# A change to a kernel

A Trainium2 kernel in raw Bass. Each change is traced through the code before it is run; then its result is given, and at the end why.

## The inputs

From the reference program:

~~~python
D_MODEL = 1024
BATCH = 1
SEQ = 1024
DEPTH = 2
DEC_BATCH = 8
DEC_SEQ = 1
PAST_LEN = 1024
PAGE_SIZE = 128
N_MIXERS = 2
N_ATTN_LAYERS = (DEPTH + N_MIXERS - 1) // N_MIXERS
N_RET_LAYERS = DEPTH // N_MIXERS
ATTN_HEAD_DIM = 64
ATTN_HEADS = D_MODEL // ATTN_HEAD_DIM
ATTN_KV_HEADS = 4
WINDOW = 128
ROPE_THETA = 10000.0
RET_KEY_DIM = 256
RET_HEADS = D_MODEL // RET_KEY_DIM
RET_VALUE_DIM = 2 * RET_KEY_DIM
RET_CHUNK = 128
D_FF = 256 * ((8 * D_MODEL // 3 + 255) // 256)
CONV_WIDTH = 3
LN_EPS = 1e-5
GN_EPS = 1e-5
DEEPNORM_ALPHA = (2.0 * DEPTH) ** 0.25
DEEPNORM_BETA = (8.0 * DEPTH) ** -0.25
kernel_name = 'swa_sink_retention_convffn_step'
_drawn_inputs = setup_inputs
def setup_inputs(seed: int = 0) -> dict:
    key = jax.random.key(seed)
    ks = jax.random.split(key, 20)
    def nrm(k, shape, scale):
        return jax.random.normal(k, shape, jnp.float32) * scale
    qkv_dim = (ATTN_HEADS + 2 * ATTN_KV_HEADS) * ATTN_HEAD_DIM
    ret_in_dim = 2 * RET_HEADS * RET_KEY_DIM + 2 * RET_HEADS * RET_VALUE_DIM
    return {
        'x_prompt': nrm(ks[0], (BATCH, SEQ, D_MODEL), 1.0),
        'x_sample': nrm(ks[1], (DEC_BATCH, DEC_SEQ, D_MODEL), 1.0),
        'cache_k_win': nrm(ks[2], (N_ATTN_LAYERS, DEC_BATCH, WINDOW, ATTN_KV_HEADS, ATTN_HEAD_DIM), 1.0),
        'cache_v_win': nrm(ks[3], (N_ATTN_LAYERS, DEC_BATCH, WINDOW, ATTN_KV_HEADS, ATTN_HEAD_DIM), 1.0),
        'state_ret': nrm(ks[4], (N_RET_LAYERS, DEC_BATCH, RET_HEADS, RET_KEY_DIM, RET_VALUE_DIM), 0.1),
        'state_conv': nrm(ks[5], (DEPTH, DEC_BATCH, CONV_WIDTH - 1, D_FF), 1.0),
        'attn_w_qkv': nrm(ks[6], (N_ATTN_LAYERS, D_MODEL, qkv_dim), D_MODEL ** -0.5),
        'attn_sinks': nrm(ks[7], (N_ATTN_LAYERS, ATTN_HEADS), 0.5),
        'attn_w_o': nrm(ks[8], (N_ATTN_LAYERS, ATTN_HEADS * ATTN_HEAD_DIM, D_MODEL), DEEPNORM_BETA * (ATTN_HEADS * ATTN_HEAD_DIM) ** -0.5),
        'ret_w_in': nrm(ks[9], (N_RET_LAYERS, D_MODEL, ret_in_dim), D_MODEL ** -0.5),
        'ret_w_o': nrm(ks[10], (N_RET_LAYERS, RET_HEADS * RET_VALUE_DIM, D_MODEL), DEEPNORM_BETA * (RET_HEADS * RET_VALUE_DIM) ** -0.5),
        'ffn_w_in': nrm(ks[11], (DEPTH, D_MODEL, 2 * D_FF), D_MODEL ** -0.5),
        'ffn_conv_w': nrm(ks[12], (DEPTH, CONV_WIDTH, D_FF), CONV_WIDTH ** -0.5),
        'ffn_conv_b': nrm(ks[13], (DEPTH, D_FF), 0.02),
        'ffn_w_out': nrm(ks[14], (DEPTH, D_FF, D_MODEL), DEEPNORM_BETA * D_FF ** -0.5),
        'ln_mix_g': 1.0 + nrm(ks[15], (DEPTH, D_MODEL), 0.02),
        'ln_mix_b': nrm(ks[16], (DEPTH, D_MODEL), 0.02),
        'ln_ffn_g': 1.0 + nrm(ks[17], (DEPTH, D_MODEL), 0.02),
        'ln_ffn_b': nrm(ks[18], (DEPTH, D_MODEL), 0.02),
    }
def setup_inputs(seed=0):
    import zlib
    import numpy as np
    out = dict(_drawn_inputs(seed))
    spreads = {}
    factors = {'attn_sinks': 46.471, 'ffn_conv_b': 8.0}
    for name, (base, spread) in spreads.items():
        noise = np.random.default_rng([zlib.crc32(name.encode()), seed]).standard_normal(out[name].shape)
        drawn = base * np.exp(spread * noise) if base else spread * noise
        out[name] = __import__('jax').numpy.asarray(drawn.astype(out[name].dtype))
    for name, factor in factors.items():
        out[name] = (out[name] * factor).astype(out[name].dtype)
    return out
~~~

## The kernel

This version passes the check below. Parts that the changes do not touch are left out, as marked.

~~~python
import numpy as np
import concourse.bass as bass
from concourse import mybir
from contextlib import ExitStack
F32 = mybir.dt.float32
F32R = mybir.dt.float32r
ALU = mybir.AluOpType
ACT = mybir.ActivationFunctionType
AXX = mybir.AxisListType.X
P = 128
D = 1024
SEQ = 1024
NS = 8
TOK = SEQ + NS
KT = D // P
NCH = 3
CH = TOK // NCH
# ... lines 18 to 25 left out
FF = 2816
FT = FF // P
NBLK = FT // 2
ALPHA = (2.0 * 2) ** 0.25
# ... lines 30 to 42 left out
AHEAD = 5
# ... lines 44 to 55 left out
J_RO = J_RIN + 12 * RH * NCH
J_FFN1 = J_RO + 8 * DOWN_J
def ended(s):
# ... lines 59 to 61 left out
    if s < S_RIN or s >= S_FFN1:
        j0, r = (J_FFN0, s - S_FFN0) if s < S_RIN else (J_FFN1, s - S_FFN1)
        if r < 4:
            return j0 + NCH * (r + 1)
        b, q = divmod(r - 4, 6)
        if b == NBLK - 1:
            return j0 + FFN_J
        return j0 + UP_J + b * (UP_J + DOWN_J) + (NCH * (q + 1) if q < 4 else UP_J + DOWN_J)
    if s < S_RO:
        return J_RIN + NCH * (s - S_RIN + 1)
# ... lines 72 to 82 stand in the diff
    "r_": ("in_ head_in qkvg0 qkvg1 turned q_hi q_lo k_hi k_lo v_hi v_lo gate inner inner_d inner_hi inner_lo out_ "
             "stats small root gated scaled back back_c o_out kv state s_hi s_lo s_out "
             "x_in x_turned x_rows x_mask st_in0 st_in1 decay spread outer x_o x_stats x_small x_root x_gated x_back x_backc "
# ... lines 86 to 92 stand in the diff
    with ctx:
        def sb(name, shape, dt=F32, c=ctx):
            return c.enter_context(nc.sbuf_tensor(name, shape, dt))
        sems = {p + n: ctx.enter_context(nc.semaphore(p + n)) for p, names in SEMS.items() for n in names}
        def sem(name):
            return sems[name]
        raw = sb("raw", [P, RAW, SLAB])
        wh = sb("wh", [P, RING, SLAB], F32R)
        wl = sb("wl", [P, RING, SLAB], F32R)
        xh = sb("xh", [P, KT, TOK], F32R)
# ... lines 103 to 108 stand in the diff
        lo_done = sem("lo_done")
        jobs = sem("jobs")
        def plus(i, per, base):
            return base if per == 0 else i * per + base
        def count(i, per, base):
            return plus(i, per, ONE + base)
        def load_slab(sp, s, i=0, n=0):
            if s >= 2:
                sp.wait_ge(lo_done, count(i, n, s - 1))
            src = A["w"][s] if n == 0 else A["w"][bass.ds(i * n + s, 1)].rearrange("a p n -> p (a n)")
            sp.dma_start(raw[:, raw_slot(s), :], src).then_inc(raw_in[raw_slot(s)], 16)
        def split_hi(act, s, i=0, n=0):
            if s >= N_SLABS or (isinstance(i, int) and s + i * n >= N_SLABS):
                return
            act.wait_ge(raw_in[raw_slot(s)], count(i, 16 * (raw_use(s + n) - raw_use(s)), 16 * raw_use(s)))
            if s >= AHEAD:
                act.wait_ge(jobs, count(i, ended(s - AHEAD + n) - ended(s - AHEAD), ended(s - AHEAD)))
            act.activation(wh[:, slot(s), :], raw[:, raw_slot(s), :], ACT.Copy).then_inc(hi_done, 1)
        def split_lo(dve, s, i=0, n=0):
            if s >= N_SLABS or (isinstance(i, int) and s + i * n >= N_SLABS):
                return
            dve.wait_ge(hi_done, count(i, n, s + 1))
            dve.tensor_tensor(wl[:, slot(s), :], raw[:, raw_slot(s), :], wh[:, slot(s), :].bitcast(F32),
                              ALU.subtract).then_inc(lo_done, 1)
        def columns(c):
            return slice(c * CH, (c + 1) * CH)
        def accumulate(pe, out, terms):
            n = len(terms)
            for k, (ah, al, bh, bl) in enumerate(terms):
                pe.matmul(out, ah, bh, start=(k == 0), stop=False)
                pe.matmul(out, ah, bl, start=False, stop=False)
                mm = pe.matmul(out, al, bh, start=False, stop=(k == n - 1))
            return mm
        def up_job(pe, out, s, c):
            def tile(w, k):
                return w[:, slot(s), k * P:(k + 1) * P]
            return accumulate(pe, out, [(tile(wh, k), tile(wl, k), xh[:, k, columns(c)], xl[:, k, columns(c)])
                                        for k in range(KT)])
        def down_job(pe, out, s, ft, c, mh, ml):
            def tile(w, k):
# ... lines 149 to 155 stand in the diff
        x_y = sem("x_y")
        with nc.Block() as block:
            def set_one(eng, n):
                for name in list(sems)[n::5]:
                    eng.sem_inc(sems[name], ONE)
            @block.sync
            def _(sp):
                set_one(sp, 0)
            @block.scalar
            def _(act):
                set_one(act, 1)
            @block.vector
            def _(dve):
                set_one(dve, 2)
            @block.tensor
            def _(pe):
                set_one(pe, 3)
            @block.gpsimd
            def _(pool):
                set_one(pool, 4)
        with nc.Block() as block:
            @block.sync
            def _(sp):
                for s in range(AHEAD):
# ... lines 180 to 201 stand in the diff
        conv_ffn(nc, A, locals(), 0)
        layer_norm(nc, A, locals(), 0, "ffn", True)
        retention_in(nc, A, locals())
        retention_core(nc, A, locals())
        retention_out(nc, A, locals())
        layer_norm(nc, A, locals(), 1, "mix", True)
        conv_ffn(nc, A, locals(), 1)
        layer_norm(nc, A, locals(), 1, "ffn", False)
def attention(nc, A, env):
    ctx, sem, bank, plus, count = env["ctx"], env["sem"], env["bank"], env["plus"], env["count"]
    xh, xl, y, wh, wl, ident = (env[n] for n in ("xh", "xl", "y", "wh", "wl", "ident"))
    jobs, lo_done = env["jobs"], env["lo_done"]
    load_slab, split_hi, split_lo = env["load_slab"], env["split_hi"], env["split_lo"]
    columns, accumulate, down_job = env["columns"], env["accumulate"], env["down_job"]
    S = {n: sem("a_" + n) for n in SEMS["a_"]}
    KR, VR = 3, 6
    with ExitStack() as c:
        def sb(name, shape, dt=F32):
            return c.enter_context(nc.sbuf_tensor("a_" + name, shape, dt))
# ... lines 221 to 228 left out
        qk = sb("qk", [P, 2, 384])
# ... lines 230 to 244 left out
        sq = sb("sq", [P, 3, NS])
# ... lines 246 to 249 left out
        sp_ = sb("sp", [32, W + 1])
# ... lines 251 to 254 left out
        def down_bank(q):
            return bank[q % 2 if q < 2 * KT else (0, 1, 3, 4)[q % 4]][:, 0:CH]
        with nc.Block() as block:
            @block.sync
            def _(sp):
                for n, t in (("cosT", cosT), ("sinT", sinT), ("mask", mask), ("sinkb", sinkb), ("sinkc", sinkc), ("same", same)):
                    sp.dma_start(t[tuple([slice(None)] * len(t.shape))], A[n]).then_inc(S["table_in"], 16)
                with sp.Fori(0, NG) as g:
                    sp.wait_ge(S["s_o"], ONE + g)
                    kcg = A["kcache"][bass.ds(g, 1)].rearrange("a d b k -> d (a b) k")
                    sp.dma_start(kc[0:HD, :, :], kcg).then_inc(S["cache_in"], 16)
                    sp.dma_start(kc[HD:P, :, :], kcg).then_inc(S["cache_in"], 16)
                    vcg = A["vcache"][bass.ds(g, 1)].rearrange("a k b d -> k (a b) d")
                    sp.dma_start(vc[:, :, 0, :], vcg).then_inc(S["cache_in"], 16)
                    sp.dma_start(vc[:, :, 1, :], vcg).then_inc(S["cache_in"], 16)
                    for j in range(ATT_S):
                        load_slab(sp, AHEAD + j, g, ATT_S)
                sp.dma_start(A["kwin_s"][:, 0:W - 1, :, :], A["kcache_rows"][:, 1:W, :, :]).then_inc(S["win_out"], 16)
                sp.dma_start(A["vwin_s"][:, 0:W - 1, :, :], A["vcache_rows"][:, 1:W, :, :]).then_inc(S["win_out"], 16)
# ... lines 274 to 280 stand in the diff
                        if b == 0:
                            pe.wait_ge(lo_done, count(g, ATT_S, 3))
                            pe.wait_ge(S["yadd"], count(g, DOWN_J, 0))
                        if b >= 2:
                            pe.wait_ge(S["v_free"], count(g, NB, b - 1))
                        o = bank[b % 2][0:m, 0:384].rearrange("m (a n) -> m a n", a=3)
                        terms = []
                        for k in range(KT):
                            t = slice(b * W, b * W + m)
                            kk = slice(k * P, (k + 1) * P)
                            terms.append((xh[:, k, t], xl[:, k, t], wh[:, 0:3, kk], wl[:, 0:3, kk]))
                        accumulate(pe, o, terms).then_inc(jobs, 1)
                    def turn(b):
                        m = P if b < NB else NS
                        pe.wait_ge(S["qk"], count(g, 2 * (NB + 1), 2 * b + 2))
                        if b >= 1:
                            pe.wait_ge(S["t_lo"], count(g, 2 * NB + 1, 2 * b))
                        pe.sem_inc(S["passed"], 1)
                        for j in range(3):
                            t = pe.transpose(bank[2][:, j * P:j * P + m], qk[0:m, b % 2, j * P:(j + 1) * P],
                                             ident[0:m, 0:m])
                        t.then_inc(S["back"], 1)
                    def scores(b):
# ... lines 304 to 308 left out
                        for h in range(GH):
                            r = slice(HD * (h % 2), HD * (h % 2) + HD)
                            q = slice(W * (h // 2), W * (h // 2) + W)
                            for k0, at, n in pieces:
                                o = bank[3 + h % 2][:, (h // 2) * 256 + at:(h // 2) * 256 + at + n]
                                mm = accumulate(pe, o, [(qh[r, q], ql[r, q], kh[r, k0:k0 + n], kl[r, k0:k0 + n])])
                        mm.then_inc(S["score"], 1)
                    def turn_probs(b):
# ... lines 317 to 319 left out
                        for t in range(0 if b else 1, 2):
                            for h in range(GH):
                                mm = pe.transpose(bank[5 + t][:, h * W:(h + 1) * W], prob[:, h, t * W:(t + 1) * W],
                                                  ident[:, :])
                        mm.then_inc(S["pt"], 1)
                    def values(b):
# ... lines 326 to 332 left out
                        accumulate(pe, bank[7][:, :], terms).then_inc(S["heads"], 1)
                    def sample_scores():
                        pe.wait_ge(S["t_lo"], count(g, 2 * NB + 1, 2 * NB + 1))
                        pe.wait_ge(S["shifted"], count(g, GH * NB, GH * NB))
                        pe.wait_ge(S["cache_in"], count(g, 64, 64))
                        for b in range(NS):
                            for h in range(2):
                                r = slice(HD * h, HD * h + HD)
                                pe.matmul(bank[3 + h][:, b * 4 + h:b * 4 + 4:2], kc[r, b, :], sq[r, 0:2, b],
                                          start=True, stop=True)
                        for b in range(NS):
                            for h in range(2):
                                r = slice(HD * h, HD * h + HD)
                                mm = pe.matmul(bank[3 + h][0:1, 32 + b * 4 + h:32 + b * 4 + 4:2], sq[r, 2, b:b + 1],
                                               sq[r, 0:2, b], start=True, stop=True)
                        mm.then_inc(S["s_sc"], 1)
                    def sample_turn():
                        pe.wait_ge(S["s_scc"], ONE + 4 * g + 4)
                        pe.sem_inc(S["passed"], 1)
                        pe.transpose(bank[2][0:32, 0:W], ss[:, :], ident[:, :])
# ... lines 353 to 358 stand in the diff
                        pe.sem_inc(S["passed"], 1)
                        pe.transpose(bank[5][:, 0:32], sp_[:, 0:W], ident[0:32, 0:32])
                        pe.matmul(bank[6][0:NS, 0:32], same[:, :], dg[:, :], start=True, stop=True).then_inc(S["s_pt"], 1)
                    def sample_values():
                        pe.wait_ge(S["s_ptc"], ONE + 2 * g + 2)
                        for b in range(NS):
                            o = bank[2][:, b * 4:b * 4 + 4]
                            pe.matmul(o, vc[:, b, :, :], spt[:, b * 4:b * 4 + 4], start=True, stop=False)
                            mm = pe.matmul(o, vs2[:, :, :], pn[:, b * 4:b * 4 + 4], start=False, stop=True)
                        mm.then_inc(S["s_o"], 1)
                    def down(q0, q1):
                        for q in range(q0, q1):
                            ch, ft = divmod(q, KT)
                            if q == 0:
                                pe.wait_ge(lo_done, count(g, ATT_S, ATT_S))
                            if ft == 0:
                                pe.wait_ge(S["heads_lo"], count(g, NB, min(NB, ((ch + 1) * CH - 1) // W + 1)))
                            if q == 2 * KT:
                                pe.wait_ge(S["s_ol"], ONE + 2 * g + 2)
# ... lines 378 to 398 left out
                    down(8, 12)
                    values(NB - 1)
                    sample_turn_probs()
                    down(12, 14)
                    sample_values()
# ... lines 404 to 410 stand in the diff
                        act.wait_ge(jobs, count(g, ATT_J, b + 1))
                        if b < NB:
                            act.wait_ge(S["heads"], count(g, NB, max(b - 4, 0)))
                            act.activation(vh[:, b % VR, :, :], bank[b % 2][:, 320:384].rearrange("m (a n) -> m a n", a=1)
                                           .to_broadcast([P, 2, HD]), ACT.Copy).then_inc(S["v_hi"], 1)
                        if b == NB - 1:
                            act.wait_ge(S["kv_out"], count(g, 64, 0))
                            act.activation(vf[:, 0, :], bank[b % 2][:, 320:384], ACT.Copy).then_inc(S["v_fp"], 1)
                        if b == NB:
                            act.wait_ge(S["s_o"], ONE + g)
                            act.activation(vs2[:, :, :], bank[b % 2][0:NS, 320:384].rearrange("m (a n) -> m a n", a=1)
                                           .to_broadcast([NS, 2, HD]), ACT.Copy).then_inc(S["v_fp"], 1)
                    def t_hi(b):
                        act.wait_ge(S["back"], count(g, NB + 1, b + 1))
                        if b < NB:
                            act.wait_ge(S["score"], count(g, NB, b))
                            act.activation(qh[:, :], bank[2][:, 0:256], ACT.Copy).then_inc(S["t_hi"], 1)
                            act.activation(kh[:, b % KR * W:(b % KR + 1) * W], bank[2][:, 256:384], ACT.Copy).then_inc(S["t_hi"], 1)
                    def exps(b):
                        act.wait_ge(S["small"], count(g, 3 * NB, 3 * b + 3))
                        k0 = 0 if b else W
# ... lines 432 to 436 left out
                    def pt_hi(b):
# ... lines 438 to 442 left out
                    def heads_hi(b):
# ... lines 444 to 491 left out
            def _(dve):
                dve.wait_ge(S["table_in"], ONE + 16 * 6)
                with dve.Fori(0, NG) as g:
# ... lines 495 to 514 left out
                    def t_lo(b):
                        if b < NB:
                            dve.wait_ge(S["t_hi"], count(g, 2 * NB, 2 * b + 2))
                            dve.tensor_tensor(ql[:, :], bank[2][:, 0:256], qh[:, :].bitcast(F32), ALU.subtract).then_inc(S["t_lo"], 1)
# ... lines 519 to 524 left out
                    def shift(b):
                        dve.wait_ge(S["score"], count(g, NB, b + 1))
                        dve.wait_ge(S["expd"], count(g, NB, b))
                        k0 = 0 if b else W
                        dve.sem_inc(S["passed"], 1)
# ... lines 530 to 535 left out
                        dve.tensor_tensor(st[:, 1, :], st[:, 0, :], sk, ALU.max).then_inc(S["small"], 1)
                        dve.wait_ge(S["small"], count(g, 3 * NB, 3 * b + 1))
                        dve.tensor_scalar(st[:, 2, :], st[:, 1, :], -1.0, None, ALU.mult).then_inc(S["small"], 1)
                        dve.tensor_tensor(st[:, 3, :], sk, st[:, 1, :], ALU.subtract).then_inc(S["small"], 1)
                    def inverse(b):
                        dve.wait_ge(S["expd"], count(g, NB, b + 1))
                        dve.wait_ge(S["probs"], count(g, NB, b))
                        dve.tensor_tensor(st[:, 6, :], st[:, 4, :], st[:, 5, :], ALU.add).then_inc(S["small2"], 1)
                        dve.wait_ge(S["small2"], count(g, NB, b + 1))
                        dve.reciprocal(st[:, 7, :], st[:, 6, :]).then_inc(S["inv"], 1)
                    def pt_lo(b):
# ... lines 547 to 550 left out
                    def heads_lo(b):
# ... lines 552 to 561 left out
                            dve.tensor_copy(ss[:, n:32:2], bank[3 + n][:, n:32:2]).then_inc(S["s_scc"], 1)
                            dve.tensor_copy(row[:, n:32:2], bank[3 + n][0:1, 32 + n:64:2]).then_inc(S["s_scc"], 1)
# ... lines 564 to 568 left out
                        dve.tensor_scalar(sst[:, 1:2], sst[:, 0:1], HD ** -0.5, skc, ALU.mult, ALU.max).then_inc(S["s_mx"], 1)
                        dve.wait_ge(S["s_mx"], count(g, 3, 1))
                        dve.tensor_scalar(sst[:, 2:3], sst[:, 1:2], -1.0, None, ALU.mult).then_inc(S["s_mx"], 1)
                        dve.tensor_tensor(sst[:, 3:4], skc, sst[:, 1:2], ALU.subtract).then_inc(S["s_mx"], 1)
                    def sample_probs():
                        dve.wait_ge(S["s_ex"], ONE + g + 1)
                        dve.tensor_tensor(sst[:, 6:7], sst[:, 4:5], sst[:, 5:6], ALU.add).then_inc(S["dchain"], 1)
# ... lines 576 to 578 left out
                        dve.tensor_scalar(sp_[:, :], sp_[:, :], sst[:, 7:8], None, ALU.mult).then_inc(S["dchain"], 1)
                        dve.wait_ge(S["dchain"], count(g, 4, 4))
                        dve.tensor_scalar(dg[:, :], ident[0:32, 0:32], sp_[:, W:W + 1], None, ALU.mult).then_inc(S["s_p"], 1)
                    def sample_probs_copy():
                        dve.wait_ge(S["s_pt"], ONE + g + 1)
                        dve.tensor_copy(spt[:, :], bank[5][:, 0:32]).then_inc(S["s_ptc"], 1)
                        dve.tensor_copy(pn[:, :], bank[6][0:NS, 0:32]).then_inc(S["s_ptc"], 1)
# ... lines 586 to 627 left out
            def _(pool):
                with pool.Fori(0, NG) as g:
                    def add_rope(b):
# ... lines 631 to 639 left out
                        pool.tensor_tensor(qk[0:m, b % 2, 256:384].rearrange("m (a n) -> m a n", a=2), twice(t1), twice(t2),
                                           ALU.add).then_inc(S["qk"], 1)
                    def probs(b):
                        pool.wait_ge(S["inv"], count(g, NB, b + 1))
                        k0 = 0 if b else W
                        pool.tensor_tensor(prob[:, :, k0:], prob[:, :, k0:],
                                           st[:, 7, :].rearrange("p (h a) -> p h a", a=1).to_broadcast([P, GH, 2 * W - k0]),
                                           ALU.mult).then_inc(S["probs"], 1)
                    for t in range(NB + 3):
                        if t >= 3:
                            probs(t - 3)
                        if t <= NB:
                            add_rope(t)
                    for j in range(3):
                        split_lo(pool, ATT_S + j, g, ATT_S)
                    pool.wait_ge(jobs, count(g, ATT_J, ATT_J))
                    for j in range(3, ATT_S):
# ... lines 657 to 686 stand in the diff
                    mm.then_inc(S["mean"], 1)
# ... lines 688 to 694 stand in the diff
                for ch in range(NCH):
# ... lines 696 to 749 stand in the diff
    jobs, lo_done = env["jobs"], env["lo_done"]
    load_slab, split_hi, split_lo = env["load_slab"], env["split_hi"], env["split_lo"]
    columns, up_job, down_job = env["columns"], env["up_job"], env["down_job"]
    s0, j0 = (S_FFN0, J_FFN0) if layer == 0 else (S_FFN1, J_FFN1)
    nm = f"f{layer}_"
    S = {n: sem(nm + n) for n in SEMS[nm]}
    IT = UP_J + DOWN_J
    LOOPS = (NBLK - 1) // 2 - layer
    with ExitStack() as c:
        def sb(name, shape, dt=F32):
            return c.enter_context(nc.sbuf_tensor(nm + name, shape, dt))
        ab = sb("ab", [P, TOK + 2])
# ... lines 762 to 766 left out
        past = sb("past", [P, FT, 2, NS])
        cout = sb("cout", [P, FT * 10])
        with nc.Block() as block:
            @block.sync
            def _(sp):
                sp.dma_start(taps[:, :], A["taps"][layer]).then_inc(S["in_"], 16)
                sp.dma_start(past[:, :, :, :], A["past"][layer]).then_inc(S["in_"], 16)
                first = s0 + AHEAD
                n = min(FFN_N, N_SLABS - first)
                with sp.Fori(0, n // 12) as i:
                    for j in range(12):
                        load_slab(sp, first + j, i, 12)
                for j in range(n // 12 * 12, n):
                    load_slab(sp, first + j)
                sp.wait_ge(S["conv"], ONE + FT * 4)
                sp.dma_start(A["conv_rows"][layer], cout[:, :]).then_inc(S["out"], 16)
                sp.dma_start(A["conv_past"][layer], past[:, :, 1, :]).then_inc(S["out"], 16)
                sp.wait_ge(S["out"], ONE + 32)
            @block.tensor
            def _(pe):
# ... lines 787 to 842 left out
            def _(act):
# ... lines 844 to 879 left out
            def _(dve):
# ... lines 881 to 941 left out
            def _(pool):
                def up(n, i=0):
                    per = 1 if n else 0
                    for t in range(2):
                        pool.wait_ge(S["h_hi"], count(i, 4 * per, 2 * n + t + 1))
                        pool.tensor_tensor(hl[:, n % 2, t, :], hf[:, :], hh[:, n % 2, t, :].bitcast(F32),
                                           ALU.subtract).then_inc(S["h_lo"], 1)
                up(0)
                with pool.Fori(0, LOOPS) as i:
                    for n in range(2):
                        up(n + 1, i)
                for i in range(LOOPS, (NBLK - 1) // 2):
                    for n in range(2):
                        up(n + 1, i)
def retention_in(nc, A, env):
    ctx, sem, bank, plus, count = env["ctx"], env["sem"], env["bank"], env["plus"], env["count"]
    jobs, lo_done = env["jobs"], env["lo_done"]
    load_slab, split_hi, split_lo = env["load_slab"], env["split_hi"], env["split_lo"]
    columns, up_job = env["columns"], env["up_job"]
    S = {n: sem("p_" + n) for n in SEMS["p_"]}
    NT = 12
    TJ = NT * NCH
    with ExitStack() as c:
        def sb(name, shape, dt=F32):
            return c.enter_context(nc.sbuf_tensor("p_" + name, shape, dt))
# ... lines 967 to 971 left out
        with nc.Block() as block:
            @block.sync
            def _(sp):
                sp.dma_start(cosR[:, :], A["cosR"]).then_inc(S["in_"], 16)
                sp.dma_start(sinR[:, :], A["sinR"]).then_inc(S["in_"], 16)
                with sp.Fori(0, RH) as h:
                    for j in range(NT):
                        load_slab(sp, S_RIN + AHEAD + j, h, NT)
            @block.tensor
            def _(pe):
                with pe.Fori(0, RH) as h:
                    for j in range(NT):
                        pe.wait_ge(lo_done, count(h, NT, S_RIN + j + 1))
                        for ch in range(NCH):
                            b = 3 * (j % 2) + ch
                            if j < 2:
                                pe.wait_ge(S["plain"], count(h, 24, 0))
                            elif j < 4:
                                pe.wait_ge(S["prod"], count(h, 24, 4 * (ch + 1)))
                            elif j < 6:
                                pe.wait_ge(S["prod"], count(h, 24, 12 + 4 * (ch + 1)))
                            else:
                                pe.wait_ge(S["plain"], count(h, 24, 3 * (j - 6) + ch + 1))
                            up_job(pe, bank[b][:, 0:CH], S_RIN + j, ch).then_inc(jobs, 1)
            @block.scalar
            def _(act):
# ... lines 998 to 1020 left out
            def _(dve):
# ... lines 1022 to 1037 left out
            def _(pool):
                with pool.Fori(0, RH) as h:
                    for pair in range(2):
                        pool.wait_ge(S["prod"], count(h, 24, 12 * (pair + 1)))
                        pool.wait_ge(S["out_r"], count(h, 64, 32 * pair))
                        pool.tensor_tensor(rot[:, 0, :], prod[:, 0, :], prod[:, 1, :], ALU.subtract).then_inc(S["rot"], 1)
                        pool.tensor_tensor(rot[:, 1, :], prod[:, 2, :], prod[:, 3, :], ALU.add).then_inc(S["rot"], 1)
def retention_core(nc, A, env):
    ctx, sem, bank, plus, count = env["ctx"], env["sem"], env["bank"], env["plus"], env["count"]
    ident, accumulate = env["ident"], env["accumulate"]
    S = {n: sem("r_" + n) for n in SEMS["r_"]}
    NT = 12
    with ExitStack() as c:
        def sb(name, shape, dt=F32):
            return c.enter_context(nc.sbuf_tensor("r_" + name, shape, dt))
# ... lines 1053 to 1083 left out
        with nc.Block() as block:
            @block.sync
            def _(sp):
# ... lines 1087 to 1090 left out
                    sp.sem_inc(S["passed"], 1)
                    sp.wait_ge(S["x_small"], count(h, 4, 0))
                    sp.sem_inc(S["passed"], 1)
# ... lines 1094 to 1096 left out
                        sp.sem_inc(S["passed"], 1)
                        sp.wait_ge(S["q_lo"], count(h, NB, max(n - 1, 0)))
                        sp.sem_inc(S["passed"], 1)
# ... lines 1100 to 1104 left out
                            sp.sem_inc(S["passed"], 1)
                            sp.wait_ge(S["x_mask"], count(h, 2, 0))
                            sp.sem_inc(S["passed"], 1)
# ... lines 1108 to 1110 left out
                        sp.sem_inc(S["passed"], 1)
                        sp.wait_ge(S["x_o"], count(h, NS, max(n - 1, 0)))
                        sp.sem_inc(S["passed"], 1)
# ... lines 1114 to 1116 left out
            def _(pe):
                pe.wait_ge(S["in_"], ONE + 16)
                with pe.Fori(0, RH) as h:
                    def turn(n):
# ... lines 1121 to 1128 left out
                        for j in range(4):
                            mm = pe.transpose(gT[:, j * W:(j + 1) * W], cx[:, n % 2, 8 + j, :], ident[:, :])
# ... lines 1131 to 1154 left out
                    def back(n):
# ... lines 1156 to 1159 left out
                        for j in range(4):
                            mm = pe.transpose(oT[:, j * W:(j + 1) * W], ga[:, j * W:(j + 1) * W], ident[:, :])
                        mm.then_inc(S["back"], 1)
                    def sample_rows():
# ... lines 1164 to 1167 left out
                        for j in range(4):
                            mm = pe.transpose(xB[0:NS, j * W:(j + 1) * W], xs[:, 8 + j, :], ident[:, :])
# ... lines 1170 to 1200 left out
                    pe.sem_inc(S["passed"], 1)
# ... lines 1202 to 1225 left out
                    def root(n):
                        act.wait_ge(S["small"], count(h, 3 * NB, 3 * n + 1))
                        act.activation(st[:, 3:4], st[:, 2:3], ACT.Sqrt).then_inc(S["root"], 1)
                    def scale(n):
                        act.wait_ge(S["gated"], count(h, NB, n + 1))
                        act.wait_ge(S["small"], count(h, 3 * NB, 3 * n + 3))
                        act.activation(ga[:, :], ga[:, :], ACT.Copy, scale=st[:, 5:6]).then_inc(S["scaled"], 1)
# ... lines 1233 to 1312 left out
                        dve.sem_inc(S["passed"], 1)
                        dve.bn_aggr(st[:, 0:2], st6[:, :]).then_inc(S["stats"], 1)
                        dve.wait_ge(S["stats"], count(h, 2 * NB, 2 * n + 2))
                        dve.tensor_scalar(st[:, 2:3], st[:, 1:2], dec[:, W + 1:W + 2], EPS, ALU.mult, ALU.add).then_inc(S["small"], 1)
# ... lines 1317 to 1324 left out
                        dve.tensor_scalar(st[:, 5:6], st[:, 4:5], dec[:, W + 2:W + 3], None, ALU.mult).then_inc(S["small"], 1)
# ... lines 1326 to 1366 left out
                    dve.sem_inc(S["passed"], 1)
# ... lines 1368 to 1379 left out
            def _(pool):
                pool.wait_ge(S["in_"], ONE + 16)
                with pool.Fori(0, RH) as h:
                    pool.wait_ge(S["head_in"], ONE + 16 * h + 16)
                    def q_lo(n):
                        pool.wait_ge(S["q_hi"], count(h, NB, n + 1))
                        pool.tensor_tensor(qkl[:, n % 2, :, :], cx[:, n % 2, 0:4, :], qkh[:, n % 2, :, :].bitcast(F32),
                                           ALU.subtract).then_inc(S["q_lo"], 1)
                    q_lo(0)
                    q_lo(1)
                    for n in range(NB):
                        pool.wait_ge(S["s_hi"], count(h, NB, n + 1))
                        pool.tensor_tensor(sl[:, :, :], state[n % 2], sh[:, :, :].bitcast(F32), ALU.subtract).then_inc(S["s_lo"], 1)
                        if n < NB - 2:
                            q_lo(n + 2)
def retention_out(nc, A, env):
    ctx, sem, bank = env["ctx"], env["sem"], env["bank"]
    y, jobs, lo_done = env["y"], env["jobs"], env["lo_done"]
    load_slab, split_hi, split_lo = env["load_slab"], env["split_hi"], env["split_lo"]
    columns, down_job = env["columns"], env["down_job"]
    S = {n: sem("o_" + n) for n in SEMS["o_"]}
    NO = 8
    with ExitStack() as c:
        def sb(name, shape, dt=F32):
            return c.enter_context(nc.sbuf_tensor("o_" + name, shape, dt))
# ... lines 1405 to 1409 left out
            def _(sp):
                for n in range(NO + 1):
                    if n < NO:
                        if n >= 2:
                            sp.wait_ge(S["lo"], ONE + n - 1)
                        sp.dma_start(of[:, n % 2, :, :], A["scr_o"][2 * n:2 * n + 2].rearrange("a p n -> p a n")).then_inc(S[f"in{n % 2}"], 16)
                    if n:
                        for j in range(2):
                            load_slab(sp, S_RO + AHEAD + 2 * (n - 1) + j)
            @block.tensor
            def _(pe):
                for n in range(NO):
                    pe.wait_ge(lo_done, ONE + S_RO + 2 * n + 2)
                    pe.wait_ge(S["lo"], ONE + n + 1)
                    for q in range(DOWN_J):
                        ft, ch = divmod(q, NCH)
                        if n * DOWN_J + q >= 8:
                            pe.wait_ge(S["yadd"], ONE + n * DOWN_J + q - 7)
                        down_job(pe, bank[q % 8][:, 0:CH], S_RO + 2 * n, ft, ch, oh[:, n % 2, :, :], ol[:, n % 2, :, :])\
                            .then_inc(jobs, 1)
            @block.scalar
            def _(act):
                for n in range(NO + 1):
                    if n < NO:
                        act.wait_ge(S[f"in{n % 2}"], ONE + 16 * (n // 2) + 16)
                        if n >= 2:
                            act.wait_ge(jobs, ONE + J_RO + DOWN_J * (n - 1))
                        act.activation(oh[:, n % 2, :, :], of[:, n % 2, :, :], ACT.Copy).then_inc(S["hi"], 1)
                    if n:
                        for j in range(2):
                            split_hi(act, S_RO + AHEAD + 2 * (n - 1) + j)
            @block.vector
            def _(dve):
                for n in range(NO):
                    for q in range(DOWN_J):
                        ft, ch = divmod(q, NCH)
                        dve.wait_ge(jobs, ONE + J_RO + DOWN_J * n + q + 1)
                        dve.tensor_tensor(y[:, ft, columns(ch)], bank[q % 8][:, 0:CH], y[:, ft, columns(ch)],
                                          ALU.add).then_inc(S["yadd"], 1)
                    for j in range(2):
                        split_lo(dve, S_RO + AHEAD + 2 * n + j)
            @block.gpsimd
            def _(pool):
                for n in range(NO):
                    pool.wait_ge(S["hi"], ONE + n + 1)
                    if n >= 2:
                        pool.wait_ge(jobs, ONE + J_RO + DOWN_J * (n - 1))
                    pool.tensor_tensor(ol[:, n % 2, :, :], of[:, n % 2, :, :], oh[:, n % 2, :, :].bitcast(F32),
                                       ALU.subtract).then_inc(S["lo"], 1)
# ... lines 1459 to 1462 left out
    inv = (f(10000.0) ** (-np.arange(half, dtype=f) / f(half))).astype(f)
# ... lines 1464 to 1552 left out
    A = {n: nc.dram_tensor("in_" + n, v.shape, F32, kind="ExternalInput").ap() for n, v in ins.items()}
# ... lines 1554 to 1561 left out
    past = r["conv_past"].transpose(0, 3, 2, 1).reshape(2, NS, FF)
# ... lines 1563 to 1569 left out
~~~

## The check

Each version is built for the chip and then run in the instruction-level simulator with its race detector on. The run must end, and the outputs must be finite and agree with the reference within bounds. A version can fail by a data race, a semaphore race, a deadlock, NaN or inf, wrong values, a read of memory that it has not written, or a refusal by the build. The simulator fills memory that was never written with NaN and refuses most reads of bytes that still belong to an earlier tile.

## Change 1, to the kernel above

~~~diff
--- before.py
+++ after.py
@@ -72,11 +72,11 @@
     return J_RO + DOWN_J * ((s - S_RO) // 2 + 1)
 ONE = 1
 SEMS = {
-    "": ("raw_in0 raw_in1 raw_in2 hi_done lo_done jobs x_in c_in x_hi x_lo x_y").split(),
-    "a_": ("table_in cache_in proj rope_t v_hi v_fp v_free qk back t_hi t_lo score shifted small small2 expd "
-             "inv probs pt pt_hi pt_lo heads heads_hi heads_lo yadd kv_out win_out s_sc s_scc s_row s_rowc "
-             "s_tr s_mx s_nm s_ex s_inv s_p s_pt s_ptc s_dg s_o s_oh s_ol dchain passed").split(),
-    "n_": "in_ mean centred squares var eps std inv scaled affine hi lo out".split(),
+    "": ("raw_in0 raw_in1 raw_in2 hi_done lo_done jobs x_in0 x_in1 x_in2 c_in x_hi x_lo x_y").split(),
+    "a_": ("table_in cache_in rope_t v_hi v_fp v_free qk back t_hi t_lo score shifted small small2 expd "
+             "inv probs pt pt_hi pt_lo heads heads_hi heads_lo yadd kv_out win_out s_sc s_scc "
+             "s_tr s_mx s_ex s_p s_pt s_ptc s_o s_oh s_ol dchain passed").split(),
+    "n_": "in_ mean centred squares var eps std inv scaled bias hi lo shift out".split(),
     "f0_": "in_ border a_in conv silu gate h_hi h_lo yadd out".split(),
     "f1_": "in_ border a_in conv silu gate h_hi h_lo yadd out".split(),
     "p_": "in_ prod rot plain out_r out_p0 out_p1".split(),
@@ -86,7 +86,7 @@
              "x_out st_out0 st_out1 passed").split(),
     "o_": "in0 in1 hi lo yadd".split(),
 }
-LN_COUNTS = {"in_": 32, "affine": KT * NCH, "out": 0} | dict.fromkeys(
+LN_COUNTS = {"in_": 16, "bias": 1, "shift": NCH, "out": 0} | dict.fromkeys(
     "mean centred squares var eps std inv scaled hi lo".split(), NCH)
 def build(nc, A):
     ctx = ExitStack()
@@ -103,6 +103,7 @@
         xl = sb("xl", [P, KT, TOK], F32R)
         y = sb("y", [P, KT, TOK])
         ident = sb("ident", [P, P])
+        ones = sb("ones", [P, P])
         bank = [ctx.enter_context(nc.psum_tensor(f"bank{n}", [P, 512], F32)) for n in range(8)]
         raw_in = [sem(f"raw_in{n}") for n in range(RAW)]
         hi_done = sem("hi_done")
@@ -149,7 +150,7 @@
                 return w[:, slot(s + k), ft * P:(ft + 1) * P]
             return accumulate(pe, out, [(tile(wh, k), tile(wl, k), mh[:, k, columns(c)], ml[:, k, columns(c)])
                                         for k in range(2)])
-        x_in = sem("x_in")
+        x_in = [sem(f"x_in{ch}") for ch in range(NCH)]
         c_in = sem("c_in")
         x_hi = sem("x_hi")
         x_lo = sem("x_lo")
@@ -180,22 +181,33 @@
                     load_slab(sp, s)
             @block.scalar
             def _(act):
-                act.dma_start(y[:, :, :], A["x"]).then_inc(x_in, 16)
+                for ch in range(NCH):
+                    act.dma_start(y[:, :, columns(ch)], A["x"][:, :, columns(ch)]).then_inc(x_in[ch], 16)
                 act.dma_start(ident[:, :], A["ident"]).then_inc(c_in, 16)
-                act.wait_ge(x_in, ONE + 16)
-                act.wait_ge(c_in, ONE + 16)
-                act.activation(xh[:, :, :], y[:, :, :], ACT.Copy).then_inc(x_hi, 1)
-                for s in range(AHEAD):
+                act.dma_start(ones[:, :], A["ones"]).then_inc(c_in, 16)
+                for ch in range(NCH):
+                    act.wait_ge(x_in[ch], ONE + 16)
+                    act.activation(xh[:, :, columns(ch)], y[:, :, columns(ch)], ACT.Copy).then_inc(x_hi, 1)
+                    split_hi(act, ch)
+                for s in range(NCH, AHEAD):
                     split_hi(act, s)
-                act.wait_ge(x_lo, ONE + 1)
-                act.activation(y[:, :, :], y[:, :, :], ACT.Copy, scale=ALPHA).then_inc(x_y, 1)
+                for ch in range(1, NCH):
+                    act.wait_ge(x_lo, ONE + ch + 1)
+                    act.activation(y[:, :, columns(ch)], y[:, :, columns(ch)], ACT.Copy, scale=ALPHA).then_inc(x_y, 1)
+                act.wait_ge(c_in, ONE + 32)
             @block.vector
             def _(dve):
-                dve.wait_ge(x_hi, ONE + 1)
-                dve.tensor_tensor(xl[:, :, :], y[:, :, :], xh[:, :, :].bitcast(F32),
-                                  ALU.subtract).then_inc(x_lo, 1)
-                for s in range(AHEAD):
+                for ch in range(NCH):
+                    dve.wait_ge(x_hi, ONE + ch + 1)
+                    dve.tensor_tensor(xl[:, :, columns(ch)], y[:, :, columns(ch)], xh[:, :, columns(ch)].bitcast(F32),
+                                      ALU.subtract).then_inc(x_lo, 1)
+                    split_lo(dve, ch)
+                for s in range(NCH, AHEAD):
                     split_lo(dve, s)
+            @block.gpsimd
+            def _(pool):
+                pool.wait_ge(x_lo, ONE + 1)
+                pool.tensor_scalar(y[:, :, columns(0)], y[:, :, columns(0)], ALPHA, None, ALU.mult).then_inc(x_y, 1)
         S_ln = {n: sem("n_" + n) for n in LN_COUNTS}
         attention(nc, A, locals())
         layer_norm(nc, A, locals(), 0, "mix", True)
@@ -274,7 +286,6 @@
                 sp.wait_ge(S["win_out"], ONE + 32)
             @block.tensor
             def _(pe):
-                pe.wait_ge(S["table_in"], ONE + 16 * 6)
                 with pe.Fori(0, NG) as g:
                     def project(b):
                         m = P if b < NB else NS
@@ -353,6 +364,7 @@
                         pe.matmul(bank[2][0:32, W:W + 1], row[:, :], ident[0:1, 0:1], start=True,
                                   stop=True).then_inc(S["s_tr"], 1)
                     def sample_turn_probs():
+                        pe.wait_ge(S["table_in"], ONE + 16 * 6)
                         pe.wait_ge(S["dchain"], count(g, 4, 4))
                         pe.wait_ge(S["s_p"], ONE + g + 1)
                         pe.wait_ge(S["pt_lo"], count(g, NB, NB))
@@ -404,7 +416,6 @@
                     down(14, DOWN_J)
             @block.scalar
             def _(act):
-                act.wait_ge(S["table_in"], ONE + 16 * 6)
                 with act.Fori(0, NG) as g:
                     def v_hi(b):
                         m = P if b < NB else NS
@@ -657,30 +668,28 @@
                         split_lo(pool, ATT_S + j, g, ATT_S)
 def layer_norm(nc, A, env, layer, which, more):
     ctx, sem, bank = env["ctx"], env["sem"], env["bank"]
-    xh, xl, y, columns = env["xh"], env["xl"], env["y"], env["columns"]
+    xh, xl, y, ones, columns = env["xh"], env["xl"], env["y"], env["ones"], env["columns"]
     nm = f"n{layer}{which}_"
     S = env["S_ln"]
     past = {n: (2 * layer + (which == "ffn")) * k for n, k in LN_COUNTS.items()}
     with ExitStack() as c:
         def sb(name, shape, dt=F32):
             return c.enter_context(nc.sbuf_tensor(nm + name, shape, dt))
-        ones = sb("ones", [P, P])
         gb = sb("gb", [P, 2, KT])
-        sq = sb("sq", [P, KT, CH])
+        ab = sb("ab", [P, KT])
+        sq = sb("sq", [P, NCH, KT, CH])
         rs = sb("rs", [P, NCH, CH])
         with nc.Block() as block:
             @block.sync
             def _(sp):
                 sp.dma_start(gb[:, :, :], A[f"ln_{which}"][layer]).then_inc(S["in_"], 16)
-                sp.dma_start(ones[:, :], A["ones"]).then_inc(S["in_"], 16)
                 if not more:
                     for ch in range(NCH):
-                        sp.wait_ge(S["affine"], ONE + KT * (ch + 1) + past["affine"])
+                        sp.wait_ge(S["shift"], ONE + ch + 1 + past["shift"])
                         sp.dma_start(A["y"][:, :, columns(ch)], y[:, :, columns(ch)]).then_inc(S["out"], 16)
                     sp.wait_ge(S["out"], ONE + 16 * NCH + past["out"])
             @block.tensor
             def _(pe):
-                pe.wait_ge(S["in_"], ONE + 32 + past["in_"])
                 def mean(ch):
                     for k in range(KT):
                         mm = pe.matmul(bank[ch][:, 0:CH], ones[:, :], y[:, k, columns(ch)], start=(k == 0), stop=(k == KT - 1))
@@ -688,7 +697,7 @@
                 def var(ch):
                     pe.wait_ge(S["squares"], ONE + ch + 1 + past["squares"])
                     for k in range(KT):
-                        mm = pe.matmul(bank[3 + ch][:, 0:CH], ones[:, :], sq[:, k, :], start=(k == 0), stop=(k == KT - 1))
+                        mm = pe.matmul(bank[3 + ch][:, 0:CH], ones[:, :], sq[:, ch, k, :], start=(k == 0), stop=(k == KT - 1))
                     mm.then_inc(S["var"], 1)
                 for ch in range(NCH):
                     mean(ch)
@@ -696,54 +705,86 @@
                     var(ch)
             @block.scalar
             def _(act):
-                act.wait_ge(S["in_"], ONE + 32 + past["in_"])
+                def root(ch):
+                    act.wait_ge(S["eps"], ONE + ch + 1 + past["eps"])
+                    act.activation(rs[:, ch, :], rs[:, ch, :], ACT.Sqrt).then_inc(S["std"], 1)
+                def hi(ch):
+                    act.wait_ge(S["scaled"], ONE + ch + 1 + past["scaled"])
+                    for k in range(KT):
+                        a = act.activation(xh[:, k, columns(ch)], y[:, k, columns(ch)], ACT.Identity, bias=gb[:, 1, k:k + 1])
+                    a.then_inc(S["hi"], 1)
+                def shift(ch):
+                    if more:
+                        act.wait_ge(S["lo"], ONE + ch + 1 + past["lo"])
+                    else:
+                        act.wait_ge(S["scaled"], ONE + ch + 1 + past["scaled"])
+                    for k in range(KT if ch < NCH - 1 or not more else KT // 2):
+                        a = act.activation(y[:, k, columns(ch)], y[:, k, columns(ch)], ACT.Identity,
+                                           bias=ab[:, k:k + 1] if more else gb[:, 1, k:k + 1], scale=ALPHA if more else 1.0)
+                    a.then_inc(S["shift"], 1)
                 for ch in range(NCH):
                     act.wait_ge(S["centred"], ONE + ch + 1 + past["centred"])
-                    if ch >= 1:
-                        act.wait_ge(S["var"], ONE + ch + past["var"])
-                    act.activation(sq[:, :, :], y[:, :, columns(ch)], ACT.Square).then_inc(S["squares"], 1)
-                    act.wait_ge(S["eps"], ONE + ch + 1 + past["eps"])
-                    act.activation(rs[:, ch, :], rs[:, ch, :], ACT.Sqrt).then_inc(S["std"], 1)
-                if more:
-                    for ch in range(NCH):
-                        act.wait_ge(S["affine"], ONE + KT * (ch + 1) + past["affine"])
-                        act.activation(xh[:, :, columns(ch)], y[:, :, columns(ch)], ACT.Copy).then_inc(S["hi"], 1)
-                        act.wait_ge(S["lo"], ONE + ch + 1 + past["lo"])
-                        act.activation(y[:, :, columns(ch)], y[:, :, columns(ch)], ACT.Copy, scale=ALPHA)
+                    act.activation(sq[:, ch, :, :], y[:, :, columns(ch)], ACT.Square).then_inc(S["squares"], 1)
+                root(0)
+                root(1)
+                act.wait_ge(S["in_"], ONE + 16 + past["in_"])
+                act.wait_ge(S["bias"], ONE + 1 + past["bias"])
+                for ch in range(NCH):
+                    if ch == NCH - 2:
+                        root(NCH - 1)
+                    if more:
+                        hi(ch)
+                    if ch:
+                        shift(ch - 1)
+                shift(NCH - 1)
             @block.vector
             def _(dve):
-                dve.wait_ge(S["in_"], ONE + 32 + past["in_"])
+                dve.wait_ge(S["in_"], ONE + 16 + past["in_"])
                 def every(t):
                     return t.rearrange("p (a n) -> p a n", a=1).to_broadcast([P, KT, CH])
                 def centre(ch):
                     dve.wait_ge(S["mean"], ONE + ch + 1 + past["mean"])
                     dve.tensor_tensor(y[:, :, columns(ch)], y[:, :, columns(ch)], every(bank[ch][:, 0:CH]),
                                       ALU.subtract).then_inc(S["centred"], 1)
-                def scale(ch):
+                def eps(ch):
                     dve.wait_ge(S["var"], ONE + ch + 1 + past["var"])
                     dve.tensor_scalar(rs[:, ch, :], bank[3 + ch][:, 0:CH], EPS, None, ALU.add).then_inc(S["eps"], 1)
+                def inverse(ch):
                     dve.wait_ge(S["std"], ONE + ch + 1 + past["std"])
                     dve.reciprocal(rs[:, ch, :], rs[:, ch, :]).then_inc(S["inv"], 1)
+                def scale(ch):
                     dve.wait_ge(S["inv"], ONE + ch + 1 + past["inv"])
-                    dve.tensor_tensor(y[:, :, columns(ch)], y[:, :, columns(ch)], every(rs[:, ch, :]),
-                                      ALU.mult).then_inc(S["scaled"], 1)
-                    dve.wait_ge(S["scaled"], ONE + ch + 1 + past["scaled"])
                     for k in range(KT):
-                        dve.tensor_scalar(y[:, k, columns(ch)], y[:, k, columns(ch)], gb[:, 0, k:k + 1], gb[:, 1, k:k + 1],
-                                          ALU.mult, ALU.add).then_inc(S["affine"], 1)
-                centre(0)
-                centre(1)
-                scale(0)
-                centre(2)
-                scale(1)
-                scale(2)
-            @block.gpsimd
-            def _(pool):
+                        a = dve.scalar_tensor_tensor(y[:, k, columns(ch)], y[:, k, columns(ch)], gb[:, 0, k:k + 1],
+                                                     rs[:, ch, :], ALU.mult, ALU.mult)
+                    a.then_inc(S["scaled"], 1)
+                def shift(ch, k0):
+                    dve.wait_ge(S["lo"], ONE + ch + 1 + past["lo"])
+                    dve.wait_ge(S["bias"], ONE + 1 + past["bias"])
+                    for k in range(k0, KT):
+                        dve.tensor_scalar(y[:, k, columns(ch)], y[:, k, columns(ch)], ALPHA, ab[:, k:k + 1], ALU.mult, ALU.add)
+                def lo(ch):
+                    dve.wait_ge(S["hi"], ONE + ch + 1 + past["hi"])
+                    for k in range(KT):
+                        a = dve.scalar_tensor_tensor(xl[:, k, columns(ch)], y[:, k, columns(ch)], gb[:, 1, k:k + 1],
+                                                     xh[:, k, columns(ch)].bitcast(F32), ALU.add, ALU.subtract)
+                    a.then_inc(S["lo"], 1)
+                for ch in range(NCH):
+                    centre(ch)
+                dve.tensor_scalar(ab[:, :], gb[:, 1, :], ALPHA, None, ALU.mult).then_inc(S["bias"], 1)
+                eps(0)
+                inverse(0)
+                for ch in range(NCH):
+                    if ch < NCH - 1:
+                        eps(ch + 1)
+                    scale(ch)
+                    if ch < NCH - 1:
+                        inverse(ch + 1)
+                    if more and ch:
+                        lo(ch - 1)
                 if more:
-                    for ch in range(NCH):
-                        pool.wait_ge(S["hi"], ONE + ch + 1 + past["hi"])
-                        pool.tensor_tensor(xl[:, :, columns(ch)], y[:, :, columns(ch)],
-                                           xh[:, :, columns(ch)].bitcast(F32), ALU.subtract).then_inc(S["lo"], 1)
+                    lo(NCH - 1)
+                    shift(NCH - 1, KT // 2)
 def conv_ffn(nc, A, env, layer):
     ctx, sem, bank, plus, count = env["ctx"], env["sem"], env["bank"], env["plus"], env["count"]
     y = env["y"]
~~~

### Trace

1. The diff, in order.
 - `SEMS`: `x_in` becomes `x_in0..2`. Six `a_` names go (`proj s_row s_rowc s_nm s_inv s_dg`). In `n_`, `affine` goes and `bias`, `shift` come.
 - `LN_COUNTS`: `in_` 16, `bias` 1, `shift` 3, `affine` gone.
 - `ones` [128,128] moves from each layer norm to the whole kernel.
 - Prologue: `y`, `xh`, `xl` are handled in three column blocks of 344. Pool scales block 0 of `y`, and ACT scales blocks 1 and 2.
 - Attention: the `table_in` wait leaves the heads of PE and ACT and appears in `sample_turn_probs`.
 - `layer_norm`: `sq` gets one slot per chunk, `ab` [128,8] is new, the affine step is folded into `scale`, `hi`, `lo` and `shift`, and Pool has no part.

2. Semaphore names. `S_ln` takes its keys from `LN_COUNTS`: in_, bias, shift, out, mean, centred, squares, var, eps, std, inv, scaled, hi, lo. Each is in the new `n_` string. `sem(f"x_in{ch}")` finds x_in0..2; the retention `x_in` has prefix `r_`. No printed line names a removed `a_` semaphore; the left-out lines cannot be examined. The total falls (+2, −6, +1), so no limit on semaphores is newly approached.

3. Prologue loads. Three DMAs write `y[:, :, columns(ch)]`, each with its own semaphore, and ACT waits 17 on each. The Trainium skill's DMA page says only the full 16 means the data has landed, and warns about sharing one semaphore between DMAs in flight; here `x_in` is not shared. `c_in` is shared by `ident` and `ones`, but the only wait is `ONE + 32`, the sum of both, which neither alone can meet.

4. Can the interleaved splits deadlock? SP loads slabs 0 and 1 freely; slab 2 waits `lo_done` 2 and slab 3 waits 3. ACT: xh block 0, split_hi(0), xh block 1, split_hi(1), xh block 2, split_hi(2). DVE: waits x_hi 2, writes xl block 0, then split_lo(0) waits hi_done 2 and sets lo_done 2. That releases slab 2, which split_hi(2) needs. split_lo(1) needs x_hi 3 and hi_done 3, both set by ACT before split_hi(2), and its lo_done 3 releases slab 3. Slab 4 needs lo_done 4, from split_lo(2) after split_hi(2). The slab order is still 0..4 on both engines, so the counts keep their meaning. No cycle.

5. Does the Pool scaling race? Pool waits x_lo 2, set when DVE has finished reading y block 0; DVE had waited x_hi 2, so ACT's read of that block is over too. Pool writes columns 0..343 in SBUF with a constant operand, which is legal. ACT scales block 1 after x_lo 3 and block 2 after x_lo 4. The three ranges are disjoint. `x_y` now gets increments from two engines, but no printed line waits on it. The later reader of `y` is in the next Block, and the unchanged structure already relies on the Block's end there: the layer norm's last ACT writes to `y` carry no increment at all.

6. `ones` before use: ACT waits c_in 33 inside the prologue Block, and the PE reads `ones` only in the first `layer_norm`, blocks later. Its contents come from `A["ones"]`, the same array as formerly.

7. Attention without the early waits. Which printed PE lines use a table? `same[:, :]` in `sample_turn_probs`, and that is where the wait of 97 now stands, ahead of the matmul. The transposes use `ident`, from the prologue. In the Fori the wait is constant and `table_in` stays at 97, so later trips pass. On ACT, printed lines read banks only; DVE still waits 97 before its loop, so values it makes from the masks and sinks are ordered through `small` and `s_mx`. Several ACT and PE bodies are left out; no table read by ACT is printed.

8. Layer norm counts. Calls use past multipliers 0, 1, 2, 3. `in_`: one DMA, 16. `bias`: one increment by DVE. `shift`: ACT increments once for each of three chunks; DVE's `shift` has no increment, so 3 per call holds. `hi` and `lo` get 3 each when `more`; the last call omits them and nothing follows. Final output waits: 1+ch+1+9, matching 9 from three calls plus the chunk.

9. Order between engines, `more` true. DVE: centre 0,1,2; ab; eps0; inverse0; eps1; scale0; inverse1; eps2; scale1; inverse2; lo0; scale2; lo1; lo2; shift2. ACT: squares 0,1,2; root0; root1; hi0; root2; hi1; shift0; hi2; shift1; shift2. PE: means, then vars.
 - inverse0 needs root0, which needs eps0: present.
 - root1 needs eps1, which precedes scale0: present. inverse1 needs root1, which precedes hi0: no circle.
 - hi0 needs scale0. root2 needs eps2, issued after inverse1. inverse2 needs root2, which follows only hi0. lo0 needs hi0.
 - shift0 needs lo0. hi2 needs scale2, which comes after lo0 and before lo1. lo1 needs hi1, which precedes shift0. lo2 needs hi2, shift2 needs lo2.
 All close. With `more` false, the ACT shifts wait `scaled` and the rest is a subset; sp waits `shift`.

10. Data hazards in `y`. scale(ch) rewrites y after `inv`, whose chain runs through std, eps, var, squares and centred, so ACT's Square and PE's mean are over. hi(ch) reads after scaled. lo(ch) reads y and xh after hi. ACT's shift writes y after lo. For chunk 2, ACT writes k 0..3 and DVE writes k 4..7: disjoint, and DVE's `lo` wait is on its own last increment, so its reads are complete. The skill's Vector page warns that DRAIN does not make a same-engine read-after-write safe: rs is covered by `inv`, `ab` by the explicit `bias` wait, y in lo by hi→scaled. Good.

11. Only the last of eight instructions (of four in ACT's `shift` of chunk 2 when `more` is true) increments `scaled`, `hi`, `lo` and `shift`. Is that enough for the ones before it? The PSUM page states ScalarE and VectorE queues are strict FIFO, and the Vector page says each DVE op normally waits for the pipe to empty. No page states completion order in so many words for ACT; a small remaining risk.

12. `sq[:, ch]` no longer needs the old wait on `var`, since each chunk has its own slot. PSUM: PE writes bank 3+ch while DVE reads banks 0..2 or an earlier 3+ch. eps(ch) waits var(ch), so no bank is shared at one time.

13. Arithmetic. scale: (y·g)·rs. hi: y + b rounded into xh. lo: (y + b) − xh. New residual: ALPHA·y + ALPHA·b, with ab = ALPHA·b on both engines. Last call: 1.0·y + b. This equals the old affine result up to rounding. `scalar_tensor_tensor` takes SBUF operands all starting at partition 0, so the quadrant warning does not apply; pointer scalars are fp32 [P,1].

14. Space. Layer norm grows by about 22 KiB: sq 33024 B, rs 4128, gb 64, ab 32. xh, xl and y take 99072 B, and `raw`, three slots of 4 KiB if SLAB is 1024, takes 12288. RING is left out; the reuse distance AHEAD=5 suggests 5 or 6 slots, 40960 to 49152 B for wh and wl. Beside `xh`, `xl`, `y`, `raw`, `wh` and `wl` that leaves over 50000 B of about 208 KiB, enough for the layer norm's 37248 B. In the other phases `ones` adds 512 B; their totals cannot be formed.

15. Weighing. No certain fault appears. The riskiest new access is the pair of shifts writing y in chunk 2 from ACT and DVE; `range(KT if ch < NCH - 1 or not more else KT // 2)` against `range(k0, KT)` with both waiting on `lo` closes it. Residual risks are an unseen table read on ACT and 512 B in a full phase. The forecast is a pass.

Verdict before the run: it passes the check (chance of passing: 88 in 100).

### Result

The version passed the check.

## Why change 1 passed

A near version deadlocked:

~~~text
DeadlockException: Deadlock detected!
simulate(): machine quiescent with 29 timeline(s) still parked — deadlock:
  core 0 I-2394: parked on SemWait { wait: SyncWait { sync_type: semaphore, id: 163, ant_name: Some("n_lo"), wait_mode: sem_ge_imm, wait_value: Some(2), wait_reg: None }, receive_overhead_ns: 8 }
  core 0 I-2466: parked on SemWait { wait: SyncWait { sync_type: semaphore, id: 158, ant_name: Some("n_std"), wait_mode: sem_ge_imm, wait_value: Some(4), wait_reg: None }, receive_overhead_ns: 7 }
[cut]
~~~

From that version to this one:

~~~diff
--- before.py
+++ after.py
@@ -731,6 +731,6 @@
                 act.wait_ge(S["bias"], ONE + 1 + past["bias"])
                 for ch in range(NCH):
-                    if ch == NCH - 1:
-                        root(ch)
+                    if ch == NCH - 2:
+                        root(NCH - 1)
                     if more:
                         hi(ch)
~~~

It holds because ACT issues the last square root before it blocks on any `lo`. The rule comes from the code: each engine meets its own waits in program order, so two engines must not each stand at a wait whose increment lies behind the other's.

DVE's order is eps(0), inverse(0), eps(1), scale(0), inverse(1), eps(2), scale(1), inverse(2), lo(0). inverse(2) waits `n_std` 4, which needs root(2); lo(0) follows it. With `if ch == NCH - 2: root(NCH - 1)`, ACT runs hi(0), root(2), hi(1), shift(0). root(2) needs only eps(2), which DVE reaches after inverse(1), so DVE passes inverse(2) and issues lo(0), which releases shift(0).

The near version had `if ch == NCH - 1: root(ch)`, so ACT ran hi(0), hi(1), shift(0), then root(2). shift(0) waits `n_lo` 2, from lo(0), behind inverse(2), which waits for root(2). The message prints these two waits: `n_lo` at 2 and `n_std` at 4, the values of the first layer norm, where `past` is 0. It names no engines; they follow from the code. The other parked timelines are cut off, and likely wait behind these two. The pass is a simulator run; no chip run is shown.

The trace in hindsight. The forecast was right. Step 9 decided it: it wrote both orders out and put root2 between hi0 and hi1, with "root2 needs eps2, issued after inverse1". It did not say that this placement is what breaks the circle, and step 15 ranked the chunk 2 shifts as riskiest instead.

One clause of step 5 is true of the code before the change and no longer holds after it: "the layer norm's last ACT writes to `y` carry no increment at all". ACT's `shift` ends in `a.then_inc(S["shift"], 1)`, as step 8 says; DVE's `shift` is the one without.

Step 7 rested on left-out ACT and PE bodies, and step 14 on a guessed RING. The pass settles for the checker the table reads, the space and, in step 11, one increment per group of instructions; on a chip that order is not run.

To carry over. When a change interleaves chunks on two engines that wait on each other, write out both program orders and check that each producer, here root(2), is issued before its engine's first wait on something the other engine issues only after consuming that product.
